# A change to a kernel

A Trainium2 kernel in raw Bass. Each change is traced through the code before it is run; then its result is given, and at the end why.

## The inputs

From the reference program:

~~~python
D_MODEL = 1024
BATCH = 1
SEQ = 256
DEPTH = 2
EPS = 1e-6
ROPE_THETA = 10000.0
MIX_WIDTH = 1024
RET_HEADS = 4
RET_HEAD_DIM = 128
RET_WIDTH = RET_HEADS * RET_HEAD_DIM
RET_CHUNK = 128
HGRN_HEADS = 4
HGRN_DK = 128
HGRN_DV = 128
HGRN_WIDTH = HGRN_HEADS * HGRN_DK
HGRN_CHUNK = 64
AB_IN = 4 * RET_WIDTH + 4 * HGRN_WIDTH
SB_HEADS = 4
SB_HEAD_DIM = 128
SB_WIDTH = SB_HEADS * SB_HEAD_DIM
DIFF_HEADS = 4
DIFF_QK_DIM = 64
DIFF_V_DIM = 128
DIFF_WIDTH = DIFF_HEADS * DIFF_V_DIM
CD_IN = 3 * SB_WIDTH + 3 * DIFF_WIDTH
Q_BLOCK = 128
N_GROUPS = 4
EXPERTS_PER_GROUP = 8
N_EXPERTS = N_GROUPS * EXPERTS_PER_GROUP
TOP_K = 2
EXPERT_FF = 512
ROW_BLOCK = 256
kernel_name = "hybrid_ret_hgrn2_stickbreak_diffattn_hiermoe"
F32 = jnp.float32
~~~

The reference program's inputs, by name, type and shape:

~~~text
x: float32 [1, 256, 1024]
positions: int32 [1, 256]
norm_mix: float32 [2, 1024]
norm_ffn: float32 [2, 1024]
w_in_ab: float32 [1, 1024, 4096]
w_out_ab: float32 [1, 1024, 1024]
ret_gnorm: float32 [1, 4, 128]
hgrn_lb_logits: float32 [3, 512]
hgrn_onorm: float32 [1, 4, 128]
w_in_cd: float32 [1, 1024, 3072]
w_out_cd: float32 [1, 1024, 1024]
diff_qnorm: float32 [1, 64]
diff_knorm: float32 [1, 64]
diff_lam_q1: float32 [1, 64]
diff_lam_k1: float32 [1, 64]
diff_lam_q2: float32 [1, 64]
diff_lam_k2: float32 [1, 64]
diff_subln: float32 [1, 128]
router_group_w: float32 [2, 1024, 4]
router_group_b: float32 [2, 4]
router_expert_w: float32 [2, 1024, 32]
router_expert_b: float32 [2, 32]
w_gate: float32 [2, 32, 1024, 512]
w_up: float32 [2, 32, 1024, 512]
w_down: float32 [2, 32, 512, 1024]
~~~

## The kernel

This version passes the check below. Parts that the changes do not touch are left out, as marked.

~~~python
from contextlib import ExitStack
import math
import numpy as np
import concourse.bass as bass
from concourse import mybir
ALU = mybir.AluOpType
ACT = mybir.ActivationFunctionType
F32 = mybir.dt.float32
I32 = mybir.dt.int32
AX = mybir.AxisListType.X
P = 128
SEQ = 256
D = 1024
LOG_EXP = "natural_log_exp_and_others"
TC = SEQ // P
KC = D // P
# ... lines 17 to 21 left out
NSUB = SEQ // SUB
# ... lines 23 to 25 left out
N_EXPERTS = N_GROUPS * PER_GROUP
# ... lines 27 to 31 left out
OVER_ROUNDS = SEQ // SLOTS - 1
FIRST_CONSTS = P + 96
KEPT_CONSTS = FIRST_CONSTS + 2 * P + SEQ + 32 + N_EXPERTS
# ... lines 35 to 39 left out
UNITS_IN = (8, 6)
# ... lines 41 to 58 left out
TRI = 384
# ... lines 60 to 62 left out
def shape_constants():
    p = np.arange(P)[:, None]
    f128, f256 = np.arange(P)[None, :], np.arange(SEQ)[None, :]
# ... lines 66 to 71 left out
    parts["ones"] = np.ones((P, SEQ))
# ... lines 73 to 96 left out
def build(nc, t, where, const_width, stop_after=4):
    with ExitStack() as ctx:
# ... lines 99 to 104 left out
        consts = sb("consts", [P, KEPT_CONSTS])
# ... lines 106 to 111 left out
        psum = ctx.enter_context(nc.psum_tensor("psum", [P, 8, 512], F32))
# ... lines 113 to 121 left out
        hT = part("last", KC * SEQ, "p (c t) -> p c t", c=KC)
        gain = part("last", D)
        def const(name):
            a, b = where[name]
            if b <= KEPT_CONSTS:
                return consts[:, a:b]
            tables, start = (masks0, KEPT_CONSTS) if b <= LAYER1_CONSTS else (masks1, LAYER1_CONSTS)
            return tables[:, a - start:b - start]
        ident, before, from_on = const("ident"), const("before"), const("from_on")
# ... lines 131 to 148 left out
        LAYER1_CONSTS = where["strict"][0]
        masks0 = part("mix", LAYER1_CONSTS - KEPT_CONSTS)
# ... lines 151 to 161 left out
        masks1 = part("mix1", const_width - LAYER1_CONSTS)
# ... lines 163 to 166 left out
        y_sb = sb("y_sb", [P, D])[:, :]
        near_k = by_head(y_sb)
        rt = sb("rt", [P, 512])[:, :]
        rank = sb("rank", [P, TC, N_EXPERTS + TILE])[:, :, :]
        wtab = sb("wtab", [P, TC, N_EXPERTS + TILE])[:, :, :]
        picked = sb("picked", [P, TC, N_EXPERTS])[:, :, :]
        xT = mixed[:, 0, :].rearrange("p (c s) -> p c s", c=KC)
        act_h = mixed[:, 1, 0:FF].rearrange("p (c s) -> p c s", c=FC)
        actT = mixed[:, 1, FF:2 * FF].rearrange("p (c s) -> p c s", c=FC)
        rw = sb("rw", [P, 2, KC, 36])
        rb = sb("rb", [P, 2, 36])
        gcol = sb("gcol", [P, 2, KC])
        lbt = sb("lbt", [P, 3, HEADS])
        lbw = sb("lbw", [P, 4, HEADS])
        dg = sb("dg", [P, 2, 64])
# ... lines 182 to 188 stand in the diff
                 "levels_ready", "scores_done", "st_ready", "pv_done", "sq_out", "out_used",
                 "roped", "turned", "turned_sb", "val_ready", "gate_sig", "gated", "mix_turned", "mixT_ready",
                 "out_first", "added", "finished", "finished_first",
                 "stick_abs", "stick_log", "stick_l", "stick_r", "stick_arg", "stick_a",
                 "diff_in", "diff_max", "diff_exp", "diff_a", "diff_turned", "diff_aT", "lam_dot", "lam_exp",
                 "logits_done", "group_max", "group_exp", "top_diff", "top_exp", "picked_ready", "ranks_done",
                 "route_ready", "norm_sq", "root_in", "root_out", "router_ready", "x_turned", "xT_first", "xT_second"]
        S = {n: sem(n) for n in names}
        proj_used = [sem(f"proj_used{i}") for i in range(2)]
        unit_landed = [sem(f"unit_landed{i}") for i in range(RING + WIDE)]
        over_landed = {(l, i): sem(f"over{l}_landed{i}") for l in range(2) for i in range(OVER_BUFFERS)}
        MOE_NAMES = ["sel_ready", "gathered", "xT_ready", "sig_ready", "act_ready",
                     "turned", "actT_ready", "y_ready", "spread_done", "round_done", "added",
                     "turn", "used"]
        M = {l: {n: sem(f"moe{l}_{n}") for n in MOE_NAMES} for l in range(2)}
# ... lines 204 to 206 left out
        for l in range(2):
            in_turn += [(l, n, p) for n, p in enumerate(PLACES_IN[l] + PLACES_OUT)]
            in_turn += [(l, UNITS_IN[l] + UNITS_OUT + u, PLACES_MOE[u % len(PLACES_MOE)]) for u in range(n_moe)]
        def unit_base(layer):
            return layer * (UNITS_IN[0] + UNITS_OUT + n_moe)
        def moe_base(layer):
            return unit_base(layer) + UNITS_IN[layer] + UNITS_OUT
# ... lines 214 to 217 left out
        def expert_unit(layer, u):
            return UNITS_IN[layer] + UNITS_OUT + u
# ... lines 220 to 239 left out
        def wait_projected(eng, n):
            eng.wait_ge(S["unit_used"], n if n <= UNITS_IN[0] else unit_base(1) + n - UNITS_IN[0])
# ... lines 242 to 246 left out
        def _(sp):
            w_in = (t["w_in_ab"], t["w_in_cd"])
            w_out = (t["w_out_ab"], t["w_out_cd"])
            def load_unit(layer, n, dst_cols, src):
                if unit_free(layer, n):
                    sp.wait_ge(S["unit_used"], unit_free(layer, n))
                sp.dma_start(dst_cols(slot(layer, n)), src).then_inc(unit_landed[unit_place(layer, n)], 16)
# ... lines 254 to 263 left out
                    load_unit(layer, expert_unit(layer, u), lambda s: s, src)
            def group_source(layer, quad, j):
                w, rows = (("w_gate", KC), ("w_up", KC), ("w_down", FC))[j // 2]
                part_ = slice((j % 2) * (rows // 2), (j % 2 + 1) * (rows // 2))
                src = t[w][layer, bass.ds(quad * TILE, TILE)].rearrange("e (p c) n -> p e c n", c=rows)[:, :, part_, :]
                return src.rearrange("p e c n -> p e (c n)")
            sp.dma_start(x[:, :, :], t["x"].rearrange("b (c p) d -> p (b c) d", p=P)).then_inc(S["x_landed"], 16)
            sp.dma_start(consts[:, 0:FIRST_CONSTS], t["consts"][:, 0:FIRST_CONSTS]).then_inc(S["first_landed"], 16)
            sp.dma_start(gain[:, :], t["norm_mix"][0:1, :].broadcast_to([P, D])).then_inc(S["gain_landed"], 16)
            def load_in(layer, n):
                b = BLOCKS[layer][n]
                src = w_in[layer][0].rearrange("(p c) n -> p c n", c=KC)[:, :, b * 512:(b + 1) * 512]
                load_unit(layer, n, lambda s: s.rearrange("p (c n) -> p c n", c=KC), src)
            load_in(0, 0)
            with nc.allow_non_contiguous_dma("small tables"):
                sp.dma_start(pos_i[:, :], t["positions"].rearrange("b (c p) -> p (b c)", p=P)).then_inc(S["pos_landed"], 16)
# ... lines 280 to 286 stand in the diff
                    (dg[:, 0, :], t["diff_qnorm"].broadcast_to([P, 64])),
                    (dg[:, 1, :], t["diff_knorm"].broadcast_to([P, 64])),
                    (dlam[:, 0, :], t["diff_lam_q1"].broadcast_to([P, 64])),
                    (dlam[:, 1, :], t["diff_lam_k1"].broadcast_to([P, 64])),
                    (dlam[:, 2, :], t["diff_lam_q2"].broadcast_to([P, 64])),
                    (dlam[:, 3, :], t["diff_lam_k2"].broadcast_to([P, 64])),
                    (subln[:, :], t["diff_subln"].broadcast_to([P, HD])),
                ]
                for l in range(2):
                    small_loads.append((gcol[:, l, :], t["norm_ffn"][l].rearrange("(c p) -> p c", p=P)))
                    small_loads.append((rw[:, l, :, 0:4], t["router_group_w"][l].rearrange("(c p) n -> p c n", p=P)))
                    small_loads.append((rw[:, l, :, 4:36], t["router_expert_w"][l].rearrange("(c p) n -> p c n", p=P)))
                    small_loads.append((rb[:, l, 0:4], t["router_group_b"][l:l + 1, :].broadcast_to([P, 4])))
                    small_loads.append((rb[:, l, 4:36], t["router_expert_b"][l:l + 1, :].broadcast_to([P, 32])))
                for dst, src in small_loads:
                    sp.dma_start(dst, src).then_inc(S["small_landed"], 16)
# ... lines 303 to 309 stand in the diff
                    sp.dma_start(masks1, t["consts"][:, LAYER1_CONSTS:]).then_inc(S["masks_landed"], 16)
                sp.wait_ge(S["gain_used"], 2 * layer + 1)
                sp.dma_start(gain[:, :], t["norm_ffn"][layer:layer + 1, :].broadcast_to([P, D])).then_inc(S["gain_landed"], 16)
                for n in range(UNITS_OUT):
                    src = w_out[layer][0, 512 * n:512 * (n + 1), :].rearrange("(c p) n -> p c n", p=P)
                    load_unit(layer, UNITS_IN[layer] + n, lambda s: s.rearrange("p (c n) -> p c n", c=4), src)
                mb = moe_base(layer)
                for u in range(4):
                    load_expert_unit(layer, u)
                sp.wait_ge(S["gated"], 2 * (layer + 1))
                for u in range(4, 10):
                    load_expert_unit(layer, u)
                sp.wait_ge(S["logits_done"], layer + 1)
                sp.wait_ge(S["normed"], TC * (2 * layer + 2))
                for u in range(10, n_moe):
                    load_expert_unit(layer, u)
                sp.wait_ge(S["route_ready"], layer + 1)
                count = sp.value_load(over_i[0:1, layer:layer + 1], min_val=0, max_val=SEQ)
                with sp.If(count > SLOTS):
                    sp.wait_ge(S["unit_used"], mb + n_moe)
                    m = M[layer]
                    def over_group(n, quad, j):
                        if not (isinstance(n, int) and n == 0 and j < OVER_BUFFERS):
                            sp.wait_ge(m["used"], n * GROUPS + (j + 1 - OVER_BUFFERS))
                        sp.dma_start(group_buffer(j % OVER_BUFFERS), group_source(layer, quad, j)).then_inc(
# ... lines 335 to 337 left out
                    with sp.Fori(1, QUADS) as i:
                        for j in range(GROUPS):
                            over_group(i, i, j)
                    with sp.Fori(1, OVER_ROUNDS) as r:
                        with sp.Fori(0, QUADS) as i:
                            for j in range(GROUPS):
                                over_group(r * QUADS + i, i, j)
                    sp.wait_ge(m["used"], OVER_ROUNDS * QUADS * GROUPS)
                with sp.Else():
                    sp.nop()
                if layer == 0:
                    sp.wait_ge(S["gain_used"], 2)
                    sp.wait_ge(S["unit_used"], last_use(0, RING + WIDE - 1))
                    sp.dma_start(gain[:, :], t["norm_mix"][1:2, :].broadcast_to([P, D])).then_inc(S["gain_landed"], 16)
            sp.wait_ge(S["finished"], 1)
            sp.dma_start(t["out"].rearrange("b (c p) d -> p (b c) d", p=P), x[:, :, :]).then_inc(S["stored"], 16)
            sp.wait_ge(S["stored"], 16)
        ACC, GATE, UP, YB = 0, 4, 5, 6
        def wait_matrices(eng, layer, rnd, i, matrices):
            if isinstance(rnd, int):
                eng.wait_ge(S["unit_used"], i * PER_QUAD + (moe_base(layer) + matrices * TILE))
            else:
                eng.wait_ge(M[layer]["used"], (rnd - 1) * (QUADS * GROUPS) + i * GROUPS + 2 * matrices)
        def start_sums(pe, layer, rnd):
            pe.wait_ge(M[layer]["y_ready"], 2 * (rnd * (QUADS + 1) + 1))
            for b in range(4):
                pe.matmul(psum[:, ACC + b, :], spread[:, 0, :], y_sb[:, 0:512], start=True, stop=False,
                          skip_group_check=True)
        def moe_pe(pe, layer, over, rnd):
# ... lines 367 to 369 left out
            def gather(chunks=KC):
                for c in range(chunks):
                    for tc in range(TC):
                        mm = pe.matmul(psum[:, YB + c // 4, (c % 4) * P:(c % 4 + 1) * P], h[:, tc, c, :],
                                       sel[:, tc, :], start=tc == 0, stop=tc == TC - 1)
                mm.then_inc(m["gathered"], 1)
            def spread_back():
                for tc in range(TC):
                    for n in range(2):
                        mm = pe.matmul(psum[:, ACC + 2 * tc + n, :], spread[:, tc, :],
                                       y_sb[:, 512 * n:512 * (n + 1)], start=False, stop=False,
                                       skip_group_check=True)
                mm.then_inc(m["spread_done"], 1)
            def over_matrix(i, matrix, out, inp, rows, width):
                for j in range(2):
# ... lines 385 to 388 left out
                    for k in range(rows // 2):
                        c = j * (rows // 2) + k
                        for n in range(width // 512):
                            for e in range(TILE):
                                slots = slice(e * SLOTS, (e + 1) * SLOTS)
                                mm = pe.matmul(psum[slots, out + n, :], inp[:, c, slots], w[:, e, k, 512 * n:512 * (n + 1)],
                                               start=c == 0, stop=c == rows - 1)
                    mm.then_inc(m["used"], 1)
            def matrix(i, matrix, out, inp, rows, width):
# ... lines 398 to 402 left out
                for c in range(rows):
                    if quartered and c % per == 0:
                        wait_unit(pe, layer, units[c // per])
                    for n in range(width // 512):
                        for e in range(TILE):
# ... lines 408 to 411 left out
                            mm = pe.matmul(psum[slots, out + n, :], inp[:, c, slots],
                                           slot(layer, unit)[:, at + 512 * n:at + 512 * (n + 1)],
                                           start=c == 0, stop=c == rows - 1)
                            if not quartered and c == rows - 1 and n == width // 512 - 1:
                                mm.then_inc(S["unit_used"], 1)
                    if quartered and (c + 1) % per == 0:
                        mm.then_inc(S["unit_used"], 1)
# ... lines 419 to 425 left out
            def quad(i, last=False):
# ... lines 427 to 436 left out
                for tc in range(TC):
                    mm = pe.transpose(psum[:, UP, tc * P:(tc + 1) * P], selw[:, tc, :], ident)
                mm.then_inc(m["turned"], 1)
# ... lines 440 to 450 left out
        def moe_act(act, layer, over, rnd):
            m = M[layer]
            n17, n16 = rnd * (QUADS + 1), rnd * QUADS
            def keep_gathered():
                nc.scalar.copy(xT, psum[:, YB:YB + 2, :].rearrange("p b (c s) -> p (b c) s", s=P)).then_inc(m["xT_ready"], 1)
            act.wait_ge(m["gathered"], n17 + 1)
            keep_gathered()
            with act.Fori(0, QUADS) as i:
# ... lines 459 to 463 left out
                nc.scalar.copy(actT, psum[:, GATE, :].rearrange("p (c s) -> p c s", c=FC))
                nc.scalar.copy(spread, psum[:, UP, 0:TC * P].rearrange("p (c s) -> p c s", c=TC)).then_inc(m["actT_ready"], 1)
                wait_matrices(act, layer, rnd, i, 3)
                nc.scalar.copy(y_sb[:, 0:512], psum[:, YB, :]).then_inc(m["y_ready"], 1)
        def clear_outputs(layer):
            nc.vector.memset(y_sb, 0.0).then_inc(M[layer]["y_ready"], 1)
            nc.vector.memset(flat(spread), 0.0).then_inc(M[layer]["y_ready"], 1)
        def moe_dve(dve, layer, over, rnd, after_one_hots=None):
# ... lines 472 to 494 left out
            with dve.Fori(0, QUADS) as i:
# ... lines 496 to 507 left out
                nc.vector.tensor_copy(y_sb[:, 512:1024], psum[:, YB + 1, :]).then_inc(m["y_ready"], 1)
# ... lines 509 to 541 left out
        def norm_apply(dve, n):
            dve.wait_ge(S["gain_landed"], 16 * (n + 1))
# ... lines 544 to 548 left out
            dve.wait_ge(S["normed"], TC * (n + 1))
            nc.vector.memset(small[:, 4:5], 0.0).then_inc(S["gain_used"], 1)
        def turn_h(pe, n):
            for tc in range(TC):
                pe.wait_ge(S["normed"], TC * n + tc + 1)
                for c in range(KC):
                    mm = pe.transpose(psum[:, c // 2, (c % 2) * SEQ + tc * P:(c % 2) * SEQ + (tc + 1) * P], h[:, tc, c, :], ident)
            mm.then_inc(S["h_turned"], 1)
        def turn_x(pe, layer):
            for tc in range(TC):
                pe.wait_ge(S["added"], TC * layer + tc + 1)
                for c in range(KC):
                    mm = pe.transpose(psum[:, 2 * tc + c // 4, (c % 4) * P:(c % 4 + 1) * P], x[:, tc, c * P:(c + 1) * P], ident)
                mm.then_inc(S["x_turned"], 1)
        def keep_xT(tc, copy):
            return copy(hT[:, :, tc * P:(tc + 1) * P], psum[:, 2 * tc:2 * tc + 2, :].rearrange("p b (c t) -> p (b c) t", t=P))
# ... lines 565 to 575 stand in the diff
        @block.tensor
        def _(pe):
            def project(layer, n, meanwhile=()):
                g = (0, UNITS_IN[0])[layer] + n
                wait_unit(pe, layer, n)
                if g >= 2:
                    pe.wait_ge(proj_used[g % 2], g // 2)
                w = slot(layer, n).rearrange("p (c n) -> p c n", c=KC)
                banks = proj(g)
                if BLOCKS[layer][n] in TURNED[layer]:
                    for m in range(HEADS):
                        for c in range(KC):
                            mm = pe.matmul(banks[:, m // 2, (m % 2) * SEQ:(m % 2 + 1) * SEQ],
                                           w[:, c, m * P:(m + 1) * P], hT[:, c, :], start=c == 0, stop=c == KC - 1)
                else:
                    for tc in range(TC):
                        for c in range(KC):
                            mm = pe.matmul(banks[:, tc, :], hT[:, c, tc * P:(tc + 1) * P], w[:, c, :],
                                           start=c == 0, stop=c == KC - 1)
                            quarter = (tc * KC + c + 1) // (KC // 2)
                            if (c + 1) % (KC // 2) == 0 and quarter <= len(meanwhile):
                                meanwhile[quarter - 1]()
                mm.then_inc(S["unit_used"], 1)
            def causal(bank, q, k):
                pe.matmul(psum[:, bank, 0:SEQ], k[:, 0:P], q, start=True, stop=True)
                return pe.matmul(psum[:, bank, SEQ:TRI], k[:, P:SEQ], q[:, P:SEQ], start=True, stop=True)
            def attend(bank, hd, s, v):
                cols = slice(hd * HD, (hd + 1) * HD)
                pe.matmul(psum[:, bank, cols], s[:, 0:P], v[:, 0, cols], start=True, stop=True)
                pe.matmul(psum[:, bank + 1, cols], s[:, P:SEQ], v[:, 0, cols], start=True, stop=False)
                mm = pe.matmul(psum[:, bank + 1, cols], s[:, SEQ:TRI], v[:, 1, cols], start=False, stop=True)
                mm.then_inc(S["pv_done"], 1)
            def turn_roped(col):
                for hd in range(HEADS):
                    for tc in range(TC):
# ... lines 611 to 631 stand in the diff
            def route_and_experts(layer):
                turn_x(pe, layer)
                pe.wait_ge(S["router_ready"], 2)
                for tc in range(TC):
                    pe.wait_ge(S[("xT_first", "xT_second")[tc]], layer + 1)
                    for c in range(KC):
                        mm = pe.matmul(psum[:, 4, tc * 36:(tc + 1) * 36], hT[:, c, tc * P:(tc + 1) * P],
                                       rw[:, layer, c, :], start=c == 0, stop=c == KC - 1)
                mm.then_inc(S["logits_done"], 1)
                start_sums(pe, layer, 0)
                pe.wait_ge(S["picked_ready"], layer + 1)
                both = picked.rearrange("p c e -> p (c e)")
                pe.matmul(psum[:, 5, 0:64], before, both, start=True, stop=False, skip_group_check=True)
                mm = pe.matmul(psum[:, 5, 32:64], ones[:, 0:P], picked[:, 0, :], start=False, stop=True, skip_group_check=True)
                mm.then_inc(S["ranks_done"], 1)
                pe.matmul(psum[:, 4, 0:32], ones[:, 0:P], picked[:, 0, :], start=True, stop=False)
                mm = pe.matmul(psum[:, 4, 0:32], ones[:, 0:P], picked[:, 1, :], start=False, stop=True)
                mm.then_inc(S["ranks_done"], 1)
                moe_pe(pe, layer, 0, 0)
                with pe.If(pe.value_load(over_i[0:1, layer:layer + 1], min_val=0, max_val=SEQ) > SLOTS):
# ... lines 652 to 655 left out
            pe.wait_ge(S["first_landed"], 16)
# ... lines 657 to 665 left out
            def scores_hgrn(hd):
                pe.wait_ge(S["near_ready"], 1)
                bank = next_scores()
                def at(t):
                    return t if t < P else t + SEQ - P
                for lo in range(0, SEQ, P):
# ... lines 672 to 674 left out
                for width, x_level in reversed(list(zip(LEVELS, levels))):
                    for lo in range(0, SEQ, 2 * width):
                        mid = lo + width
                        cols = at(mid) if width < P else P
                        mm = pe.matmul(psum[lo % P:lo % P + width, bank, cols:cols + width], x_level[:, hd, lo:mid],
                                       x_level[:, hd, mid:mid + width], start=True, stop=True, skip_group_check=True)
                mm.then_inc(S["scores_done"], 1)
# ... lines 682 to 684 left out
            for n in range(4):
                project(0, n)
# ... lines 687 to 689 left out
            project(0, 4)
# ... lines 691 to 693 left out
            turn_roped(GROUP_W)
            project(0, 5)
            scores_hgrn(2)
            pe.wait_ge(S["turned_sb"], 2)
            pe.wait_ge(S["val_ready"], 1)
            scores_ret(0)
            scores_ret(1)
            for hd in range(HEADS):
                pe.wait_ge(S["st_ready"], 3 + hd + 1)
                attend(6, hd, st[:, hd % 2, :], val)
                if hd + 2 < HEADS:
                    scores_ret(hd + 2)
            scores_hgrn(3)
            project(0, 6)
            pe.wait_ge(S["val_ready"], 2)
# ... lines 709 to 715 stand in the diff
            turn_h(pe, 2)
            pe.wait_ge(S["hT_ready"], 4)
            def stick_scores(hd):
                if hd >= 1:
                    pe.wait_ge(S["stick_abs"], hd)
                else:
                    pe.wait_ge(S["turned_sb"], 4)
                causal(4, qT[:, hd, :], kT[:, hd, :]).then_inc(S["scores_done"], 1)
            def stick_sums(hd):
                pe.wait_ge(S["stick_l"], hd + 1)
                if hd >= 1:
                    pe.wait_ge(S["stick_arg"], hd)
                pe.matmul(psum[:, 5, 0:SEQ], from_on, sbl[:, 0:SEQ], start=True, stop=False, skip_group_check=True)
                pe.matmul(psum[:, 5, P:SEQ], ones[:, 0:P], sbl[:, SEQ:TRI], start=False, stop=True, skip_group_check=True)
                mm = pe.matmul(psum[:, 5, SEQ:TRI], from_on, sbl[:, SEQ:TRI], start=True, stop=True, skip_group_check=True)
                mm.then_inc(S["stick_r"], 1)
            def diff_scores(hd):
                if hd >= 1:
                    pe.wait_ge(S["diff_in"], hd)
                for part_ in range(2):
                    rows = slice(64 * part_, 64 * part_ + 64)
                    pe.matmul(psum[:, 6 + part_, 0:P], q2T[rows, hd, 0:P], k2T[rows, hd, 0:P], start=True, stop=True)
                    mm = pe.matmul(psum[:, 6 + part_, P:TRI], q2T[rows, hd, P:SEQ], k2T[rows, hd, :], start=True, stop=True)
                mm.then_inc(S["scores_done"], 1)
            def diff_turn(hd):
# ... lines 741 to 745 left out
                pe.transpose(psum[:, hd % 2, P:SEQ], a[:, P:SEQ], ident)
                pe.transpose(psum[:, hd % 2, SEQ:TRI], a[:, SEQ:TRI], ident).then_inc(S["diff_turned"], 1)
            project(1, 0)
            project(1, 1)
            stick_scores(0)
            project(1, 2)
            stick_sums(0)
            stick_scores(1)
            project(1, 3)
# ... lines 755 to 758 left out
            project(1, 4)
# ... lines 760 to 768 left out
                diff_scores(1)
            def turn_and_score(hd):
                pe.wait_ge(proj_used[0], 7)
                diff_turn(hd)
                diff_scores(hd + 2)
            def diff_attend(hd):
                pe.wait_ge(S["diff_aT"], hd + 1)
                attend(2, hd, st[:, hd % 2, :], val2)
            project(1, 5, (last_stick_sums, lambda: turn_and_score(0), lambda: turn_and_score(1)))
            pe.wait_ge(proj_used[1], 7)
            diff_attend(0)
            diff_attend(1)
            pe.wait_ge(S["val_ready"], 4)
            pe.wait_ge(S["stick_a"], HEADS)
            for hd in range(HEADS):
                attend(4, hd, sta[:, hd, :], val)
# ... lines 785 to 790 stand in the diff
        def _(act):
            turn = InTurn(act, S["act_turn"])
            def take_over_rounds(layer):
                with act.If(act.value_load(over_i[0:1, layer:layer + 1], min_val=0, max_val=SEQ) > SLOTS):
                    with act.Fori(0, OVER_ROUNDS) as r:
                        moe_act(act, layer, 1, r + 1)
                with act.Else():
                    act.nop()
            def keep_turned(dst, n):
                act.wait_ge(S["turned"], n)
                nc.scalar.copy(dst.rearrange("p (b a) t -> p b (a t)", b=2), psum[:, 6:8, :]).then_inc(S["turned_sb"], 1)
# ... lines 802 to 810 stand in the diff
                keep_xT(0, nc.scalar.copy).then_inc(S["xT_first"], 1)
                square(act, 2 * layer + 1, 1)
                take_root(act, turn)
            def route(layer):
                act.wait_ge(S["group_max"], layer + 1)
                nc.scalar.activation(rt[:, 0:8], rt[:, 0:8], ACT.Exp).then_inc(S["group_exp"], 1)
                act.wait_ge(S["top_diff"], layer + 1)
                nc.scalar.activation(rt[:, 8:10], rt[:, 8:10], ACT.Exp).then_inc(S["top_exp"], 1)
                nc.scalar.preload_act_table(ACT.Sigmoid)
            def keep_values(dst, g, ready):
                wait_projected(act, g + 1)
                nc.scalar.copy(flat(dst), flat(proj(g))).then_inc(S["val_ready"], 1)
                act.wait_ge(S["val_ready"], ready)
                nc.scalar.copy(small[0:1, 61:62], small[0:1, 60:61]).then_inc(proj_used[g % 2], 1)
            nc.scalar.preload_act_table_set(LOG_EXP)
            act.wait_ge(S["x_landed"], 16)
# ... lines 827 to 838 left out
            turn(nc.scalar.copy(small[0:1, 60:61], small[0:1, 0:1]))
            nc.scalar.copy(small[0:1, 61:62], small[0:1, 60:61]).then_inc(proj_used[0], 1)
# ... lines 841 to 846 left out
            for i, x_level in enumerate(levels):
                act.wait_ge(S["level_in"], i + 1)
                nc.scalar.activation(flat(x_level), flat(x_level), ACT.Exp).then_inc(S["level_exp"], 1)
            wait_projected(act, 2)
            nc.scalar.activation(flat(q2T), flat(proj(1)), ACT.Sigmoid).then_inc(S["q_sig"], 1)
            nc.scalar.preload_act_table_set(LOG_EXP)
            keep_turned(qT, 1)
            keep_values(val, 4, 1)
            keep_turned(kT, 2)
            keep_values(val2, 5, 2)
            act.wait_ge(S["pv_done"], HEADS)
            nc.scalar.activation(tmp, flat(psum[:, 6:8, :]), ACT.Square).then_inc(S["sq_out"], 1)
            take_root(act, turn)
            wait_projected(act, 7)
            nc.scalar.activation(flat(kT), flat(proj(6)), ACT.Sigmoid).then_inc(S["gate_sig"], 1)
            nc.scalar.preload_act_table_set(LOG_EXP)
# ... lines 863 to 868 stand in the diff
            route(0)
            moe_act(act, 0, 0, 0)
            take_over_rounds(0)
            nc.scalar.preload_act_table_set(LOG_EXP)
            act.wait_ge(S["finished_first"], 1)
            norm_act(act, 2)
            take_root(act, turn)
            hT_half(2)
            act.wait_ge(S["lam_dot"], 1)
            nc.scalar.activation(small[:, 40:42], small[:, 40:42], ACT.Exp).then_inc(S["lam_exp"], 1)
            for n in range(2):
                wait_projected(act, 9 + n)
                nc.scalar.copy((qT, kT)[n].rearrange("p h t -> p (h t)"), flat(proj(8 + n))).then_inc(S["turned_sb"], 1)
                act.wait_ge(S["turned_sb"], 3 + n)
                nc.scalar.copy(small[0:1, 61:62], small[0:1, 60:61]).then_inc(proj_used[n], 1)
            def stick_softplus(hd):
# ... lines 885 to 905 left out
            def diff_keep(hd):
                act.wait_ge(S["diff_turned"], hd + 1)
                nc.scalar.copy(st[:, hd % 2, :], psum[:, hd % 2, 0:TRI]).then_inc(S["diff_aT"], 1)
# ... lines 909 to 918 left out
            stick_exp(2)
            keep_values(val2, 12, 3)
            stick_softplus(3)
            keep_turned(k2T, 4)
            diff_exp(0)
            stick_exp(3)
            diff_exp(1)
            diff_keep(0)
            diff_exp(2)
            diff_keep(1)
            keep_values(val, 13, 4)
            diff_exp(3)
            for hd in range(2, HEADS):
                act.wait_ge(S["pv_done"], 2 * HEADS + hd - 1)
                diff_keep(hd)
# ... lines 934 to 939 stand in the diff
            take_over_rounds(1)
        @block.gpsimd
        def _(pool):
            for layer in range(2):
                pool.wait_ge(S["gain_landed"], 16 * (2 * layer + 2))
                for tc in range(TC):
                    pool.wait_ge(S["added"], 2 * layer + tc + 1)
                    nc.gpsimd.tensor_tensor(
                        h[:, tc].rearrange("p c q -> p q c"), x[:, tc, :].rearrange("p (q c) -> p q c", c=KC),
                        gain[:, :].rearrange("p (q c) -> p q c", c=KC), ALU.mult).then_inc(S["normed"], 1)
                pool.wait_ge(S["normed"], TC * (2 * layer + 2))
                nc.gpsimd.memset(small[:, 62 + layer:63 + layer], 0.0).then_inc(S["gain_used"], 1)
        @block.vector
        def _(dve):
            turn = InTurn(dve, S["dve_turn"])
# ... lines 955 to 958 left out
            def finish_mixer(layer):
                dve.wait_ge(S["mix_turned"], 2 * layer + 2)
                keep_mixT(1, V.tensor_copy).then_inc(S["mixT_ready"], 1)
                for tc in range(TC):
                    if tc == 0:
                        dve.wait_ge(S["out_first"], layer + 1)
                    else:
                        dve.wait_ge(S["unit_used"], moe_base(layer))
                    V.tensor_tensor(x[:, tc, :], x[:, tc, :], flat(psum[:, 4 + 2 * tc:6 + 2 * tc, :]),
                                    ALU.add).then_inc(S["added"], 1)
                dve.wait_ge(S["added"], 2 * layer + 2)
                dve.wait_ge(S["x_turned"], TC * layer + 2)
                keep_xT(1, V.tensor_copy).then_inc(S["xT_second"], 1)
                norm_root(dve, turn, 2 * layer + 1)
            def rope_by_head(src, dst, width, cols, t1, t2):
                half = width // 2
                n = GROUP_W // width
                x1, x2 = src[:, :, :, 0:half], src[:, :, :, half:width]
                for_all = lambda tab: tab[:, :, cols].unsqueeze(2).broadcast_to([P, TC, n, half])
# ... lines 978 to 980 left out
                turn(V.tensor_tensor(dst[:, :, :, 0:half], t1, t2, ALU.subtract))
                turn(V.tensor_tensor(t1, x2, c, ALU.mult))
                turn(V.tensor_tensor(t2, x1, s, ALU.mult))
                return V.tensor_tensor(dst[:, :, :, half:width], t1, t2, ALU.add)
# ... lines 985 to 1072 left out
            def take_over_rounds(layer):
                with dve.If(dve.value_load(over_i[0:1, layer:layer + 1], min_val=0, max_val=SEQ) > SLOTS):
# ... lines 1075 to 1081 left out
            dve.wait_ge(S["x_landed"], 16)
            norm_root(dve, turn, 0)
            norm_apply(dve, 0)
            dve.wait_ge(S["first_landed"], 16)
            dve.wait_ge(S["pos_landed"], 16)
# ... lines 1087 to 1095 left out
            dve.wait_ge(S["lb_landed"], 16)
# ... lines 1097 to 1099 left out
            and_wait(dve, V.tensor_tensor(lbt[:, :, :], lbt[:, :, :], lb4.unsqueeze(1).broadcast_to([P, 3, HEADS]), ALU.subtract),
                     S["lb_in"], 1)
            dve.wait_ge(S["lb_exp"], 1)
            turn(V.tensor_tensor(lb4, lbt[:, 0, :], lbt[:, 1, :], ALU.add))
            turn(V.tensor_tensor(lb4, lb4, lbt[:, 2, :], ALU.add))
            turn(V.reciprocal(lb4, lb4))
            turn(V.tensor_tensor(lbw[:, 0, :], lbt[:, 0, :], lb4, ALU.mult))
            turn(V.tensor_scalar(lbw[:, 1, :], lbw[:, 0, :], -1.0, 1.0, ALU.mult, ALU.add))
            dve.wait_ge(S["rope_ready"], 1)
            turn(V.tensor_tensor(cos_t, cos_t, cos_t, ALU.mult))
            turn(V.tensor_scalar(cos_t, cos_t, -2.0, 1.0, ALU.mult, ALU.add))
            dve.wait_ge(S["f_sig"], 1)
            for hd in range(HEADS):
                cols = slice(hd * SEQ, (hd + 1) * SEQ)
                V.tensor_scalar(tmp[:, cols], tmp[:, cols], lbw[:, 1, hd:hd + 1], lbw[:, 0, hd:hd + 1], ALU.mult, ALU.add)
                r = V.tensor_scalar(k2T[:, hd, :], cumf[:, hd, :], lbw[:, 1, hd:hd + 1], None, ALU.mult)
# ... lines 1116 to 1122 stand in the diff
            sub = flat(cumf).rearrange("p (i s) -> p i s", s=SUB)
            V.tensor_tensor(tmp.rearrange("p (i s) -> p i s", s=SUB), sub,
                            sub[:, :, SUB // 2 - 1].unsqueeze(2).broadcast_to([P, HEADS * NSUB, SUB]),
                            ALU.subtract).then_inc(S["mid_in"], 1)
            def sides(a, width):
                v = flat(a).rearrange("p (i b s) -> p i b s", b=2, s=width)
                return v[:, :, 0, :], v[:, :, 1, :]
            for width, x_level in zip(LEVELS, levels):
                keys, queries = sides(cumf, width)
                key_part, query_part = sides(x_level, width)
                border = keys[:, :, width - 1].unsqueeze(2).broadcast_to([P, HEADS * SEQ // (2 * width), width])
                V.tensor_tensor(key_part, border, keys, ALU.subtract)
                V.tensor_tensor(query_part, queries, border, ALU.subtract).then_inc(S["level_in"], 1)
            dve.wait_ge(S["q_sig"], 1)
            and_wait(dve, V.tensor_tensor(flat(q2T), flat(proj(1)), flat(q2T), ALU.mult), proj_used[1], 1)
            dve.wait_ge(S["mid_exp"], 1)
# ... lines 1139 to 1145 left out
            def rope_ret(g, col):
# ... lines 1147 to 1150 left out
                V.memset(small[:, 4:5], 0.0).then_inc(proj_used[g % 2], 1)
# ... lines 1152 to 1154 left out
            def silu_gate(g, dst):
                dve.wait_ge(S["gate_sig"], g - 5)
                and_wait(dve, V.tensor_tensor(dst, flat(proj(g)), dst, ALU.mult), proj_used[g % 2], 4)
            def gated_norm(which, bank, col):
                dve.wait_ge(S["sq_out"], which + 1)
                r = inverse_rms(tmp.rearrange("p (n d) -> p n d", d=HD), 20 + 8 * which, 8, HD)
                out = mixed[:, :, col:col + GROUP_W]
                o = heads(psum[:, bank:bank + 2, :])
                and_wait(dve, V.tensor_tensor(heads(out), o, r.rearrange("p (c h) -> p c h", c=TC).unsqueeze(3)
                                              .broadcast_to([P, TC, HEADS, HD]), ALU.mult), S["out_used"], which + 1)
                g = retg[:, which, :].unsqueeze(1).broadcast_to([P, TC, GROUP_W])
                turn(V.tensor_tensor(out, out, g, ALU.mult))
            def gate_it(which, gate, col):
                out = mixed[:, :, col:col + GROUP_W]
                V.tensor_tensor(out, out, gate.rearrange("p h t -> p (h t)").rearrange("p (c n) -> p c n", c=TC),
# ... lines 1170 to 1175 stand in the diff
            mask(2, st2[:, 2, :], const("causal_scale"))
            for hd in range(HEADS):
                if hd >= 2:
                    dve.wait_ge(S["pv_done"], hd - 1)
                mask(3 + hd, st[:, hd % 2, :], decay(hd))
            mask(7, st2[:, 3, :], const("causal_scale"))
            dve.wait_ge(S["small_landed"], 16 * N_SMALL)
            for l in range(2):
                V.tensor_tensor(rw[:, l], rw[:, l], gcol[:, l, :].unsqueeze(2).broadcast_to([P, KC, 36]),
                                ALU.mult).then_inc(S["router_ready"], 1)
            gated_norm(0, 6, 0)
            silu_gate(6, flat(kT))
            gate_it(0, kT, 0)
            gated_norm(1, 4, GROUP_W)
            silu_gate(7, flat(qT))
            gate_it(1, qT, GROUP_W)
            finish_mixer(0)
# ... lines 1193 to 1212 left out
            def stick_l(hd):
                dve.wait_ge(S["masks_landed"], 16)
# ... lines 1215 to 1222 left out
            def qk_norm_rope(n):
# ... lines 1224 to 1228 left out
                and_wait(dve, V.tensor_tensor(y, by(proj(g)), r.rearrange("p (c n) -> p c n", c=TC).unsqueeze(3)
                                              .broadcast_to([P, TC, 8, 64]), ALU.mult), proj_used[g % 2], 6)
# ... lines 1231 to 1272 left out
            for hd in range(HEADS):
# ... lines 1274 to 1276 left out
                if hd == 2:
                    dve.wait_ge(S["pv_done"], 3 * HEADS + 2)
                    V.tensor_copy(mixed[:, :, 0:GROUP_W], psum[:, 4:6, :]).then_inc(S["gated"], 1)
# ... lines 1280 to 1289 left out
            r.then_inc(S["gated"], 1)
            finish_mixer(1)
# ... lines 1292 to 1300 left out
def kernel(**inputs):
# ... lines 1302 to 1304 left out
    consts, where = shape_constants()
    arrays = {f"in_{n}": np.ascontiguousarray(inputs[n]) for n in PARAMS}
    arrays["in_consts"] = consts
    t = {n[3:]: nc.dram_tensor(n, a.shape, mybir.dt.from_np(a.dtype), kind="ExternalInput").ap()
         for n, a in arrays.items()}
    t["out"] = nc.dram_tensor("out", (1, SEQ, D), F32, kind="ExternalOutput").ap()
    build(nc, t, where, consts.shape[1])
    r = run_bass_kernel_spmd(nc, [arrays], core_ids=[0])
    return r.results[0]["out"]
~~~

## The check

Each version is built for the chip and then run in the instruction-level simulator with its race detector on. The run must end, and the outputs must be finite and agree with the reference within bounds. A version can fail by a data race, a semaphore race, a deadlock, NaN or inf, wrong values, a read of memory that it has not written, or a refusal by the build. The simulator fills memory that was never written with NaN and refuses most reads of bytes that still belong to an earlier tile. The race detector takes semaphore waits and drains, with what follows from them, as order. Queue order serves between TensorE's matmuls and transposes, except in the row-tile case below; on another engine it does not order a compute instruction's write after an earlier compute instruction's read, whatever the distance. It also counts as data races, when nothing orders them, two engines on one PSUM bank and 32-partition quadrant, reads included; two matmuls from different row tiles of one tiling mode into one bank and quadrant; and two Pool instructions in which different Q7 cores both read or both write the same 16 partitions, the cores being counted from each operand's start partition. A wait on an engine's compute instruction covers its earlier compute instructions. Most reads of SBUF or PSUM bytes last written under another tensor's name are refused, padding included.

## Change 1, to the kernel above

~~~diff
--- before.py
+++ after.py
@@ -182,7 +182,7 @@
         dlam = sb("dlam", [P, 4, 64])
         subln = sb("subln", [P, HD])
         over_i = sb("over_i", [P, 2], I32)
-        names = ["small_landed", "x_landed", "first_landed", "pos_landed", "lb_landed", "masks_landed", "consts_landed", "gain_landed", "gain_used", "unit_used", "stored",
+        names = ["small_landed", "x_landed", "first_landed", "pos_landed", "lb_landed", "masks0_landed", "masks_landed", "consts_landed", "gain_landed", "gain_used", "unit_used", "stored",
                  "act_turn", "dve_turn", "rope_args", "rope_ready", "pos_ready",
                  "squares", "normed", "h_turned", "hT_ready", "lb_in", "lb_exp",
                  "f_sig", "f_ready", "f_log", "cum_ready", "q_sig", "mid_in", "mid_exp", "level_in", "level_exp", "near_ready",
@@ -280,7 +280,9 @@
                 sp.dma_start(lbt[:, :, :], t["hgrn_lb_logits"].rearrange("r (h p) -> p r h", p=P)).then_inc(S["lb_landed"], 16)
                 load_in(0, 1)
                 sp.dma_start(consts[:, FIRST_CONSTS:], t["consts"][:, FIRST_CONSTS:KEPT_CONSTS]).then_inc(S["consts_landed"], 16)
-                sp.dma_start(masks0, t["consts"][:, KEPT_CONSTS:LAYER1_CONSTS]).then_inc(S["consts_landed"], 16)
+                load_in(0, 2)
+                load_in(0, 3)
+                sp.dma_start(masks0, t["consts"][:, KEPT_CONSTS:LAYER1_CONSTS]).then_inc(S["masks0_landed"], 16)
                 small_loads = [
                     (retg[:, 0, :], t["ret_gnorm"].rearrange("a h d -> a (h d)").broadcast_to([P, GROUP_W])),
                     (retg[:, 1, :], t["hgrn_onorm"].rearrange("a h d -> a (h d)").broadcast_to([P, GROUP_W])),
@@ -303,7 +305,7 @@
             assert len(small_loads) == N_SMALL
             for layer in range(2):
                 base = unit_base(layer)
-                for n in range(2 if layer == 0 else 0, UNITS_IN[layer]):
+                for n in range(4 if layer == 0 else 0, UNITS_IN[layer]):
                     load_in(layer, n)
                 if layer == 1:
                     sp.wait_ge(S["finished_first"], 1)
@@ -565,11 +567,13 @@
         def turn_mixed(pe, half):
             for tc in range(TC):
                 for c in range(4):
-                    mm = pe.transpose(psum[:, c // 2, (c % 2) * SEQ + tc * P:(c % 2) * SEQ + (tc + 1) * P],
+                    mm = pe.transpose(psum[:, 2 * half + c // 2, (c % 2) * SEQ + tc * P:(c % 2) * SEQ + (tc + 1) * P],
                                       mixed[:, tc, (4 * half + c) * P:(4 * half + c + 1) * P], ident)
             mm.then_inc(S["mix_turned"], 1)
+        def mixT(half):
+            return hT[:, 4:8, :] if half else y_sb.rearrange("p (c t) -> p c t", c=4)
         def keep_mixT(half, copy):
-            return copy(hT[:, 4 * half:4 * half + 4, :].rearrange("p (b c) t -> p b (c t)", b=2), psum[:, 0:2, :])
+            return copy(mixT(half).rearrange("p (b c) t -> p b (c t)", b=2), psum[:, 2 * half:2 * half + 2, :])
         def keep_hT(half, copy):
             return copy(hT[:, 4 * half:4 * half + 4, :].rearrange("p (b c) t -> p b (c t)", b=2),
                         psum[:, 2 * half:2 * half + 2, :])
@@ -611,21 +615,23 @@
                         mm = pe.transpose(psum[:, 6 + hd // 2, (hd % 2) * SEQ + tc * P:(hd % 2) * SEQ + (tc + 1) * P],
                                           mixed[:, tc, col + hd * HD:col + (hd + 1) * HD], ident)
                 mm.then_inc(S["turned"], 1)
+            def turn_half(layer, half):
+                pe.wait_ge(S["gated"], 2 * layer + half + 1)
+                pe.wait_ge(proj_used[half], (4, 7)[layer])
+                turn_mixed(pe, half)
             def project_out(layer):
                 for half in range(2):
-                    pe.wait_ge(S["gated"], 2 * layer + half + 1)
-                    if half == 0:
-                        pe.wait_ge(proj_used[0], (4, 7)[layer])
-                    turn_mixed(pe, half)
                     pe.wait_ge(S["mixT_ready"], 2 * layer + half + 1)
                     wait_unit(pe, layer, UNITS_IN[layer] + half)
                     w = slot(layer, UNITS_IN[layer] + half).rearrange("p (c n) -> p c n", c=4)
                     for tc in range(TC):
                         for c in range(4):
                             for n in range(2):
-                                mm = pe.matmul(psum[:, 4 + 2 * tc + n, :], hT[:, 4 * half + c, tc * P:(tc + 1) * P],
+                                mm = pe.matmul(psum[:, 4 + 2 * tc + n, :], mixT(half)[:, c, tc * P:(tc + 1) * P],
                                                w[:, c, 512 * n:512 * (n + 1)], start=half == 0 and c == 0,
                                                stop=half == 1 and c == 3)
+                        if half == 0 and tc == 0:
+                            turn_half(layer, 1)
                         if half == 1 and tc == 0:
                             mm.then_inc(S["out_first"], 1)
                     mm.then_inc(S["unit_used"], 1)
@@ -709,7 +715,7 @@
             pe.wait_ge(S["st_ready"], 2 * HEADS)
             for hd in range(HEADS):
                 attend(4, hd, st2[:, hd, :], val2)
-            project(0, 7)
+            project(0, 7, (lambda: None, lambda: turn_half(0, 0)))
             pe.wait_ge(S["out_used"], 2)
             project_out(0)
             route_and_experts(0)
@@ -785,6 +791,7 @@
             for hd in range(2, HEADS):
                 diff_turn(hd)
                 diff_attend(hd)
+            turn_half(1, 0)
             project_out(1)
             route_and_experts(1)
         @block.scalar
@@ -802,9 +809,10 @@
             def hT_half(n):
                 act.wait_ge(S["h_turned"], n // 2 + 1)
                 keep_hT(0, nc.scalar.copy).then_inc(S["hT_ready"], 1)
-            def finish_mixer(layer):
+            def keep_first_half(layer):
                 act.wait_ge(S["mix_turned"], 2 * layer + 1)
                 keep_mixT(0, nc.scalar.copy).then_inc(S["mixT_ready"], 1)
+            def finish_mixer(layer):
                 nc.scalar.preload_act_table_set(LOG_EXP)
                 square(act, 2 * layer + 1, 0)
                 act.wait_ge(S["x_turned"], TC * layer + 1)
@@ -863,6 +871,7 @@
             act.wait_ge(S["pv_done"], 2 * HEADS)
             nc.scalar.activation(tmp, flat(psum[:, 4:6, :]), ACT.Square).then_inc(S["sq_out"], 1)
             take_root(act, turn)
+            keep_first_half(0)
             wait_projected(act, 8)
             nc.scalar.activation(flat(qT), flat(proj(7)), ACT.Sigmoid).then_inc(S["gate_sig"], 1)
             finish_mixer(0)
@@ -934,6 +943,7 @@
             act.wait_ge(S["pv_done"], 4 * HEADS)
             nc.scalar.activation(tmp1, flat(psum[:, 2:4, :]), ACT.Square).then_inc(S["sq_out"], 1)
             take_root(act, turn)
+            keep_first_half(1)
             finish_mixer(1)
             route(1)
             moe_act(act, 1, 0, 0)
@@ -1116,7 +1126,7 @@
             turn(r)
             and_wait(dve, V.tensor_scalar(tmp, tmp, F_FLOOR, None, ALU.max), S["f_ready"], 1)
             dve.wait_ge(S["f_log"], 1)
-            dve.wait_ge(S["consts_landed"], 32)
+            dve.wait_ge(S["consts_landed"], 16)
             for hd in range(HEADS):
                 r = V.tensor_tensor_scan(cumf[:, hd, :], ones, tmp[:, hd * SEQ:(hd + 1) * SEQ], 0.0, ALU.mult, ALU.add)
             and_wait(dve, r, S["cum_ready"], 1)
@@ -1170,6 +1180,7 @@
                                 ALU.mult).then_inc(S["gated"], 1)
             decay = lambda hd: const("decay")[:, hd * TRI:(hd + 1) * TRI]
             rope_ret(2, 0)
+            dve.wait_ge(S["masks0_landed"], 16)
             mask(0, st2[:, 0, :], const("causal_scale"))
             rope_ret(3, GROUP_W)
             mask(1, st2[:, 1, :], const("causal_scale"))
~~~

### Trace

1. The hunks in order.
   - `names`: adds semaphore `masks0_landed`.
   - SP loads: `load_in(0, 2)` and `load_in(0, 3)` move ahead of the `masks0` DMA, which now increments `masks0_landed`.
   - SP loop: layer 0 starts at n = 4.
   - `turn_mixed`/`keep_mixT`: half 0 uses banks 0-1, half 1 banks 2-3. Half 0 is kept in `y_sb`, half 1 in `hT[:, 4:8, :]`.
   - `turn_half`: new. `project_out` calls it for half 1 after half 0's tc = 0.
   - `project(0, 7, ...)`: calls `turn_half(0, 0)` at its second quarter.
   - `turn_half(1, 0)`: placed before `project_out(1)`.
   - ACT: `finish_mixer` is split, and `keep_first_half` runs after `take_root`.
   - DVE: `consts_landed` 32 becomes 16, and a `masks0_landed` 16 wait goes before `mask(0, ...)`.

2. SP side. Are all loads issued once? Units 0 and 1 go out as before, 2 and 3 now early, and `range(4 ...)` gives 4 to 7. If `unit_free` makes unit 2 or 3 wait, it waits on earlier projections. Those need x, gain, the first constants, positions and lb, all issued above. No cycle starts there.

3. Constants. `consts_landed` now receives a single 16, and the printed wait asks for 16. The scan's `ones` lies in `consts`: KEPT_CONSTS is FIRST_CONSTS + 2·128 + 256 + 32 + 32, with room for `before`, `from_on` and the 256-wide `ones`. `masks0` is first read, as printed, by `mask(0, ...)` through `const("causal_scale")`, below the new wait; `decay` follows later on the same engine after that wait. Any other wait on `consts_landed` for 32 would lie in lines left out; none is printed.

4. Is `meanwhile` executed for block 7 of layer 0? It runs only in the non-turned branch. The DVE gates with `gate.rearrange("p h t -> p (h t)").rearrange("p (c n) -> p c n", c=TC)`, so the projection is token-major and takes that branch. At tc = 0, c = 3, quarter 1 calls the empty lambda. At c = 7, (0·8 + 8)//4 = 2 calls `turn_half(0, 0)`. Quarters 3 and 4 exceed length 2. The `mm` of `project` is its own local, so the final `unit_used` increment stays on the last matmul.

5. Can that call deadlock? PE stands in project 7 waiting for `gated` ≥ 1 and `proj_used[0]` ≥ 4.
   - DVE: `gated_norm(0, 6, 0)` needs `sq_out` 1, from `pv_done` 4. `silu_gate(6)` needs `gate_sig` 1, from project 6. `gate_it(0)` then increments `gated`. None needs project 7.
   - ACT: before `keep_first_half(0)` it squares at `pv_done` 8, issued before project 7. Its `take_root` serves `gated_norm(1, ...)`, which the DVE reaches after `gate_it(0)`.
   - ACT then waits for `mix_turned` 1, copies, and only afterwards waits for projection 8.
   
   PE resumes at `gated` 1, so the chain is acyclic.

6. PSUM in layer 0. Projection banks alternate 0-1 and 2-3: layer 1 waits for `proj_used[0]` 7 before `diff_turn` uses banks 0-1, and for `proj_used[1]` 7 before `attend(2, ...)`. Projection 6 holds 0-1, projection 7 holds 2-3. Half 0 enters 0-1 after `proj_used[0]` 4, which the DVE gives after its gate product, itself after ACT's sigmoid. The matmuls of tc = 0 in bank 2 are complete in group terms when the transposes go out. The ACT copy of 0-1 runs beside PE in 2-3, different banks. By the Trainium skill's PSUM page, a collision needs the same bank and quadrant.

7. Half 1 goes to banks 2-3. `proj_used[1]` reaches 4 through g = 1, 3, 5, 7, the last from `silu_gate(7)` after `gate_sig` 2. `gated` 2 follows. ACT's sigmoid of projection 7 comes after `keep_first_half(0)`, already satisfied, so PE may wait there inside `project_out`. The DVE copy reads 2-3 while PE writes 6-7 for tc = 1.

8. Is `y_sb` free in layer 0? It also serves as `near_k`, under the same tensor name. All `scores_hgrn` calls precede project 6 on PE, and `mix_turned` 1 is on a later PE instruction. The tensor-engine page of the Trainium skill says matmuls complete in program order, so that increment covers those reads. Shapes: 4 × 256 = 1024 = D, and the copy is [P, 2, 512] on both sides.

9. Is `hT` safe? Project 7 is still reading `hT` when half 0 is kept, but half 0 goes to `y_sb`. Half 1 is written by the DVE after `mix_turned` 2, which follows project 7 on PE.

10. The next overwrite of `y_sb` is `clear_outputs`, a DVE memset. Could it hit while half-0 matmuls read `y_sb`? Its call is in lines left out. `finish_mixer` on the DVE waits for `out_first`, incremented on half 1's tc = 0, after every half-0 matmul. A clear issued after `finish_mixer` is therefore ordered. A clear placed earlier is not visible in the printed lines.

11. Semaphore counts. `mixT_ready`: ACT gives 1. PE waits for 1 before half 0's matmuls and before half 1's transposes, and the DVE gives 2 only after those. The two increments are ordered, so there is no semaphore race. Then `turn_x` reuses banks 0-3 after `mixT_ready` 2. ACT's `keep_xT(0, ...)` writes `hT` after `x_turned`, behind all of `project_out`.

12. Layer 1. `turn_half(1, 0)` waits for `gated` 3 (stick copy out of banks 4-5 at `pv_done` 14 = 8 + 2 + 4) and `proj_used[0]` 7 (g = 8, 10, 12). Banks 0-1 last held diff transposes, copied by `diff_keep`; `diff_attend(3)` waited for `diff_aT` 4. Half 1 reuses banks 2-3, which hold the diff attention. Those are read by ACT's Square and by the DVE norm, both before `gated` 4, which `turn_half(1, 1)` awaits. `proj_used[1]` 7 comes from g = 9, 11, 13. ACT squares at `pv_done` 16, takes the root, then keeps half 0; PE reaches `turn_half(1, 0)` without needing that root, so no cycle appears. `y_sb` was last read by layer 0's PE matmuls, earlier on the same queue than the increment of `mix_turned` to 3.

13. `project_out(0)` writes banks 4-7 after `out_used` 2, given before `silu_gate(7)` and reachable from ACT's earlier root. In layer 1 banks 4-5 are released by `gated` 3, and banks 6-7 by the last diff head's softmax ahead of `diff_turn(3)`. The engines and memories of the changed copies and transposes are legal: ACT and DVE read PSUM, and PE reads SBUF.

14. Weighing: no printed line gives a failure. The riskiest new access is half 0 in `y_sb`, closed on the front by `mix_turned` and at the back by `out_first`, assuming the clear follows `finish_mixer`. The unseen clear and any unseen `consts_landed` wait are the residual risks. The forecast is a pass.

Verdict before the run: it passes the check (chance of passing: 82 in 100).

### Result

The version passed the check. It also gave the right result on a Trainium2 chip.

## Why change 1 passed

A near version failed with a semaphore race:

~~~text
SemaphoreRace: DVE (I-4781) waits for semaphore $106 consts_landed >= 16, which can be met by SP (I-59) (incremented it to 16) and also by SP (I-62) (incremented it to 32): on hardware the wait may pass after either.
~~~

From that version to this one:

~~~diff
--- before.py
+++ after.py
@@ -183,5 +183,5 @@
         subln = sb("subln", [P, HD])
         over_i = sb("over_i", [P, 2], I32)
-        names = ["small_landed", "x_landed", "first_landed", "pos_landed", "lb_landed", "masks_landed", "consts_landed", "gain_landed", "gain_used", "unit_used", "stored",
+        names = ["small_landed", "x_landed", "first_landed", "pos_landed", "lb_landed", "masks0_landed", "masks_landed", "consts_landed", "gain_landed", "gain_used", "unit_used", "stored",
                  "act_turn", "dve_turn", "rope_args", "rope_ready", "pos_ready",
                  "squares", "normed", "h_turned", "hT_ready", "lb_in", "lb_exp",
@@ -283,5 +283,5 @@
                 load_in(0, 2)
                 load_in(0, 3)
-                sp.dma_start(masks0, t["consts"][:, KEPT_CONSTS:LAYER1_CONSTS]).then_inc(S["consts_landed"], 16)
+                sp.dma_start(masks0, t["consts"][:, KEPT_CONSTS:LAYER1_CONSTS]).then_inc(S["masks0_landed"], 16)
                 small_loads = [
                     (retg[:, 0, :], t["ret_gnorm"].rearrange("a h d -> a (h d)").broadcast_to([P, GROUP_W])),
@@ -1181,5 +1181,5 @@
             decay = lambda hd: const("decay")[:, hd * TRI:(hd + 1) * TRI]
             rope_ret(2, 0)
-            dve.wait_ge(S["consts_landed"], 32)
+            dve.wait_ge(S["masks0_landed"], 16)
             mask(0, st2[:, 0, :], const("causal_scale"))
             rope_ret(3, GROUP_W)
~~~

The place most easily broken is the split of the constant loads. The kept constants and `masks0` formerly shared `consts_landed`, and one DVE wait for 32 covered both. Now the DVE waits twice: for the kept constants before the scan that reads `ones`, and for `masks0` before `mask(0, ...)`.

In the near version both DMAs still incremented `consts_landed`. The message names the result: the wait for 16 can be met by SP (I-59), which brought it to 16, and also by SP (I-62), which brought it to 32. I-62 is likely the `masks0` DMA. The Trainium skill's DMA page gives the reason: up to 16 engines each post a +1 and finish independently, so two DMAs in flight on one semaphore can fill a count of 16 before the first has fully landed. The scan could then read constants not yet in SBUF.

This version's `.then_inc(S["masks0_landed"], 16)` leaves `consts_landed` one increment of 16, so `dve.wait_ge(S["consts_landed"], 16)` has one meaning. `dve.wait_ge(S["masks0_landed"], 16)` stands before the first printed read of the masks. In the kernel before the change the wait was for 32, the full total of both DMAs, which only both complete loads can reach.

The trace in hindsight. The forecast was right. Step 3 decided it: `consts_landed` receives a single 16 and the printed wait asks for 16, while `masks0` has its own semaphore and its own wait before `mask(0, ...)`. It did not state the rule behind the separate semaphore, that two DMAs in flight can jointly meet a wait for 16. The place of `clear_outputs` in step 10 and any other `consts_landed` wait in step 3 rested on left-out lines; step 12's claim on the DVE norm and step 13's on the last softmax did too. The pass settles these for the simulated run.

To carry over. When one wait for the total of two DMAs is split so that the first load can be awaited alone, check that the two DMAs no longer share a semaphore, or that the later one's increments are ordered after that wait or after the first one's increments, since otherwise they can help meet the smaller count.
